# A change to a kernel

A Trainium2 kernel in raw Bass. Each change is traced through the code before it is run; then its result is given, and at the end why.

## The inputs

From the reference program:

~~~python
D_MODEL = 2048
BATCH = 1
SEQ = 256
DEPTH = 1
GLA_HEADS = 4
GLA_DK = D_MODEL // 2
GLA_DV = D_MODEL
GLA_HK = GLA_DK // GLA_HEADS
GLA_HV = GLA_DV // GLA_HEADS
GLA_RANK = 16
GLA_TAU = 16.0
GLA_CHUNK = 64
FOX_HEADS = 16
FOX_HD = D_MODEL // FOX_HEADS
FOX_BLOCK = 128
FOX_W = FOX_HEADS * FOX_HD
D_FF = 4 * D_MODEL
N_MOD = 6
EPS = 1e-6
IN_SIZES = (GLA_DK, GLA_DK, GLA_DV, GLA_DV, GLA_RANK,
            FOX_W, FOX_W, FOX_W, FOX_HEADS,
            D_MODEL, D_MODEL)
D_IN = 2 * GLA_DK + 2 * GLA_DV + GLA_RANK + 3 * FOX_W + FOX_HEADS + 2 * D_MODEL
kernel_name = "hybrid_gla_fox_adaln_block"
_drawn_inputs = setup_inputs
def setup_inputs(seed: int = 0) -> dict:
    key = jax.random.key(seed)
    ks = jax.random.split(key, 20)
    f32 = jnp.float32
    nrm = lambda k, shape, s: jax.random.normal(k, shape, f32) * s
    D = D_MODEL
    return {
        "x": nrm(ks[0], (BATCH, SEQ, D), 1.0),
        "c": nrm(ks[1], (BATCH, D), 1.0),
        "w_ada": nrm(ks[2], (DEPTH, D, N_MOD * D), 0.5 * D ** -0.5),
        "b_ada": nrm(ks[3], (DEPTH, N_MOD * D), 0.01),
        "g_norm1": 1.0 + nrm(ks[4], (DEPTH, D), 0.05),
        "w_in": nrm(ks[5], (DEPTH, D, D_IN), D ** -0.5),
        "w_gla_a_up": nrm(ks[6], (DEPTH, GLA_RANK, GLA_DK), GLA_RANK ** -0.5),
        "b_gla_a": 1.0 + nrm(ks[7], (DEPTH, GLA_DK), 0.5),
        "g_gla_out": 1.0 + nrm(ks[8], (DEPTH, GLA_HV), 0.05),
        "b_fox_f": 2.0 + nrm(ks[9], (DEPTH, FOX_HEADS), 1.0),
        "w_proj_gla": nrm(ks[10], (DEPTH, GLA_DV, D), GLA_DV ** -0.5),
        "w_proj_fox": nrm(ks[11], (DEPTH, FOX_W, D), FOX_W ** -0.5),
        "w_out": nrm(ks[12], (DEPTH, D, D), D ** -0.5),
        "g_norm2": 1.0 + nrm(ks[13], (DEPTH, D), 0.05),
        "w_ff1": nrm(ks[14], (DEPTH, D, D_FF), D ** -0.5),
        "w_ff2": nrm(ks[15], (DEPTH, D_FF, D), D_FF ** -0.5),
        "g_final": 1.0 + nrm(ks[16], (D,), 0.05),
    }
def setup_inputs(seed=0):
    import zlib
    import numpy as np
    out = dict(_drawn_inputs(seed))
    spreads = {}
    factors = {'b_ada': 3.465, 'g_norm1': 4.654, 'g_gla_out': 8.0, 'g_norm2': 8.0}
    for name, (base, spread) in spreads.items():
        noise = np.random.default_rng([zlib.crc32(name.encode()), seed]).standard_normal(out[name].shape)
        drawn = base * np.exp(spread * noise) if base else spread * noise
        out[name] = __import__('jax').numpy.asarray(drawn.astype(out[name].dtype))
    for name, factor in factors.items():
        out[name] = (out[name] * factor).astype(out[name].dtype)
    return out
~~~

## The kernel

This version passes the check below. Parts that the changes do not touch are left out, as marked.

~~~python
import concourse.bass as bass
from concourse import mybir
F32 = mybir.dt.float32
F32R = mybir.dt.float32r
ACT = mybir.ActivationFunctionType
ALU = mybir.AluOpType
AX_X = mybir.AxisListType.X
P = 128
D = 2048
S = 256
TT = S // P
KT = D // P
NB = 512
KU = 2
# ... lines 15 to 37 left out
SEC = {name: s for s, name in enumerate(NAME)}
TURN = {name: n for n, name in enumerate(name for name in NAME if name[0] in ("fq", "fk", "qk", "up"))}
# ... lines 40 to 45 left out
CHUNKS = (8, 8)
STARTS = [sum(CHUNKS[:_c]) for _c in range(len(CHUNKS))]
UNITS = [(name, (k0 + k) // KU) for k0, w in zip(STARTS, CHUNKS) for name in HEAD for k in range(0, w, KU)]
UNITS += [(name, u) for name in NAME[len(HEAD):] for u in range(UG)]
UNIT = {what: g for g, what in enumerate(UNITS)}
BANKS, USE = {}, {}
_used = [0] * 6
for _s, _name in enumerate(NAME):
    BANKS[_name] = (2 * _s, 2 * _s + 1) if _s < 3 else (0, 1) if _s % 2 else (2, 3)
    for _b in BANKS[_name]:
        _used[_b] += 1
    USE[_name] = _used[BANKS[_name][0]]
FRING = 14
FIRST = 2 * len(CHUNKS)
PIECE = []
for _n in range(FIRST):
    _rows = 8 // CHUNKS[_n // 2]
    PIECE += [(_n, _k, _rows) for _k in range(0, KT, _rows)]
PIECES = len(PIECE)
P_LAST = [max(p for p in range(PIECES) if PIECE[p][0] == n) for n in range(FIRST)]
P_0 = [0] + [p + 1 for p in P_LAST]
def full(p):
# ... lines 68 to 75 stand in the diff
LOADED, SPLIT, RUN = [0] * (PIECES + 1), [0] * (PIECES + 1), [0] * (PIECES + 1)
_g = 0
for _c, _units in enumerate(EARLY):
    _p0, _p1 = P_0[2 * _c + 2], P_LAST[2 * _c + 3] + 1
    for _i in range(_units):
        _g += 1
        _p = _p0 - 1 + _i * (_p1 - _p0) // _units
        _run = _p + 3 if _p + 3 < _p1 - 3 or _p + 3 > _p1 - 1 else _p1 - 1
        for _upto, _q in ((LOADED, _p), (SPLIT, max(_p + 2, _p0)), (RUN, max(_run, _p0 + 1))):
            for _r in range(_q, PIECES + 1):
                _upto[_r] = _g
ROW_G = _g
AHEAD = [1] + [sum(EARLY[:_c]) for _c in range(1, len(EARLY))] + [ROW_G + 1]
ADA0 = 2 * FIRST
# ... lines 90 to 96 left out
def pieces_done(m, k):
    return 2 * (PIECES + m * KT + k + 1)
# ... lines 99 to 119 left out
for _pos, (_kind, _what) in enumerate(STREAM):
    _loads = 2 if _kind == "g" and UNITS[_what][0][0] == "qk" else 1
    LANDED.append((LANDED[_pos - RING] if _pos >= RING else 0) + 16 * _loads)
def build(nc, x, c, w_ada, b_ada, g_norm1, w_in, w_gla_a_up, b_gla_a, g_gla_out, b_fox_f,
# ... lines 124 to 126 left out
    def region(size):
        offset[0] += size
        assert offset[0] <= nc.sbuf_usable_end, (offset[0], nc.sbuf_usable_end)
        return offset[0] - size
    def at(name, shape, off, dt=F32):
        return nc.alloc_sbuf_tensor_at(name, shape, dt, offset=off)
    def new(name, shape, dt=F32):
        size = 4
        for n in shape[1:]:
            size *= n
        return at(name, shape, region((size + 31) // 32 * 32), dt)
    raw = [new(f"raw{i}", [P, KU, NB]) for i in range(RING)]
    whi = [new(f"whi{i}", [P, KU, NB], F32R) for i in range(WRING)]
    wlo = [new(f"wlo{i}", [P, KU, NB], F32R) for i in range(WRING)]
    hT = new("hT", [P, KT, 2, S], F32R)
    ro = region(KT * 2 * S * 4)
    obT = at("obT", [P, KT, 2, S], ro, F32R)
    small = at("small", [P, KT, CH], ro)
    shi = at("shi", [P, KT, CH], ro + 4096, F32R)
    slo = at("slo", [P, KT, CH], ro + 8192, F32R)
    r1 = region(KT * 2 * S * 4)
# ... lines 148 to 152 left out
    rm = region(KT * S * 4)
    fq = at("fq", [P, 4, S], rm)
    fk = at("fk", [P, 4, S], rm + 4096)
    fv = at("fv", [P, TT, NB], rm + 8192)
    fs = at("fs", [P, 2, 3 * P], rm + 12288)
    qk_tok = at("qk_tok", [P, TT, NB], rm)
    mtok = at("mtok", [P, TT, D], rm)
    gate2 = at("gate2", [P, D], rm)
    gfin = at("gfin", [P, D], rm + 8192)
    gs = region(12288)
    gt = region(15360)
    gq, gk, gv, gg = ([at(n + "0", shape, r1 + 16384 + o)] + [at(n, shape, gs + o)] * 3
                      for n, shape, o in (("gq", [P, 2, S], 0), ("gk", [P, 2, S], 2048),
                                          ("gv", [P, TT, NB], 4096), ("gg", [P, TT, NB], 8192)))
    la = at("la", [P, TT, 2, NB], gs)
    fqk_tok = at("fqk_tok", [P, TT, NB], gs + 8192)
# ... lines 169 to 178 left out
    bih = at("bih", [P, 2 * NB], gs + 4096)
# ... lines 180 to 192 left out
    lft = at("lft", [P, TT, FH], gt + 13312)
    xl = at("xl", [P, TT, D], gs)
    gate1 = at("gate1", [P, D], gs + 16384)
    junk = at("junk", [P, NB], gs + 16384)
    rb = region(8192)
    bT = at("bT", [P, 8, S], rb)
    lm = at("lm", [P, TT, 2, NB], rb)
    gz = at("gz", [P, TT, NB], rb)
    mt = at("mt", [P, TT, NB], rb + 4096)
    t5 = at("t5", [P, TT, NB], rb)
    rt = at("rt", [P, TT, NB], rb + 4096)
    first = [at(f"first{i}", [P, 2 * NB], off) for i, off in enumerate(
        [rm + 4096 * i for i in range(4)] + [ro + 4096 * i for i in range(1, 8)] + [rb, rb + 4096, gs + 8192])]
    ident = new("ident", [P, P])
    ones = new("ones", [P, P])
    rmask = region(2 * P * 4)
# ... lines 209 to 215 stand in the diff
    modc = new("modc", [P, 4, KT])
    gcol = new("gcol", [P, 2, KT])
    cond = new("cond", [P, KT])
    vrow = at("vrow", [2 * KT, P], gs)
    ctmp = at("ctmp", [P, KT], gs + 512)
    ctm2 = at("ctm2", [P, KT], gs + 576)
    xs = at("xs", [P, 3, S], gs + 1024)
    cumc = new("cumc", [P, TT, FH])
    bf = new("bf", [CH, 1])
    neghalf = new("neghalf", [P, 2])
    nst = new("nst", [P, 6, 2])
    nsq = new("nsq", [P, 4, TT])
    fst = new("fst", [P, 2, 6])
    ps = [nc.alloc_psum_tensor(f"ps{i}", [P, 512], F32) for i in range(8)]
# ... lines 230 to 241 left out
    s_fraw = [nc.alloc_semaphore(f"s_fraw{i}") for i in range(FRING)]
# ... lines 243 to 254 left out
    s_cond = nc.alloc_semaphore("s_cond")
# ... lines 256 to 258 left out
    s_rrow = nc.alloc_semaphore("s_rrow")
    s_xg = nc.alloc_semaphore("s_xg")
    s_ya = nc.alloc_semaphore("s_ya")
    s_yo = nc.alloc_semaphore("s_yo")
    s_nms = nc.alloc_semaphore("s_nms")
    s_ny = nc.alloc_semaphore("s_ny")
    s_nr = nc.alloc_semaphore("s_nr")
    s_xna = nc.alloc_semaphore("s_xna")
    s_xnd = nc.alloc_semaphore("s_xnd")
# ... lines 268 to 273 stand in the diff
    s_hl = nc.alloc_semaphore("s_hl")
    s_ada = nc.alloc_semaphore("s_ada")
    s_modmm = nc.alloc_semaphore("s_modmm")
    s_mod = nc.alloc_semaphore("s_mod")
    s_hi = nc.alloc_semaphore("s_hi")
    s_lo = nc.alloc_semaphore("s_lo")
    s_pe = nc.alloc_semaphore("s_pe")
    s_bank = nc.alloc_semaphore("s_bank")
    s_bk = [nc.alloc_semaphore(f"s_bk{i}") for i in range(6)]
# ... lines 283 to 308 left out
    s_p = nc.alloc_semaphore("s_p")
# ... lines 310 to 343 left out
    def source(g):
# ... lines 345 to 353 left out
        if what == "down":
            k0 = KT * (it // 4) + KU * u
            return [wf2_v[:, k0:k0 + KU, NB * (it % 4):NB * (it % 4) + NB]]
# ... lines 357 to 369 left out
    with nc.Block() as block:
        @block.sync
        def _(sp):
            def load_bias(ag, col):
                if ag:
                    sp.wait_ge(s_ada, pieces_done(ag - 1, 0))
                sp.dma_start(bi[0:1, :], b_ada[0:1, col:col + 2 * NB]).then_inc(s_bi, 16)
            def load_first(p):
                n, k, rows = PIECE[p]
                w = CHUNKS[n // 2] * P
                col = STARTS[n // 2] * P + (0 if n % 2 else D)
                if p == P_0[n]:
                    if n:
                        sp.wait_ge(s_ada, 2 * (P_0[n - 1] + 1))
                    sp.dma_start(bih[0:1, 0:w], b_ada[0:1, col:col + w]).then_inc(s_bih, 16)
# ... lines 385 to 390 stand in the diff
                kind, what = STREAM[pos]
                if kind == "a" and what[1] == 0:
                    load_bias(what[0], ADA_COL[what[0]])
                if pos >= RING:
                    kind_, what_ = STREAM[pos - RING]
                    if kind_ == "g":
                        sp.wait_ge(s_lo, what_ + 1)
                    else:
                        sp.wait_ge(s_ada, pieces_done(*what_))
                r = raw[pos % RING]
                if kind == "a":
                    m, k = what
                    sp.dma_start(r[:].rearrange("p k n -> p (k n)"), w_ada_v[:, k, ADA_COL[m]:ADA_COL[m] + 2 * NB]
                                 ).then_inc(s_raw[pos % RING], 16)
                else:
                    parts = source(what)
                    n = NB // len(parts)
                    for a, src in enumerate(parts):
                        sp.dma_start(r[:, :, a * n:a * n + n], src).then_inc(s_raw[pos % RING], 16)
            sp.dma_start(x_in[:], x_v).then_inc(s_x, 16)
            sp.wait_ge(s_init, 1)
            loaded = 0
            for p in range(PIECES):
                load_first(p)
                while loaded < LOADED[p]:
                    load(loaded)
                    loaded += 1
            for pos in range(ROW_G, len(STREAM)):
                if pos == G_FOX:
                    sp.wait_ge(s_zero, 1)
                    sp.dma_start(small[:, :, 0:RANK], w_in_v[:, :, C_LOW:C_LOW + RANK]).then_inc(s_small, 16)
                    sp.dma_start(small[:, :, 32:32 + FH], w_in_v[:, :, C_FL:C_FL + FH]).then_inc(s_small, 16)
                load(pos)
            for h in range(2):
                half = slice(h * (D // 2), (h + 1) * (D // 2))
                for t, done in enumerate((s_yo, s_ya)):
                    sp.wait_ge(done, h + 1)
                    sp.dma_start(out_v[:, t, half], xl[:, t, half]).then_inc(s_out, 16)
            sp.wait_ge(s_out, 16 * 2 * TT)
        @block.gpsimd
        def _(pool):
# ... lines 432 to 434 left out
            nc.gpsimd.memset(ones[:], 1.0).then_inc(s_ones, 1)
# ... lines 436 to 451 left out
                nc.gpsimd.affine_select(out=fm[:, b * P:b * P + P], in_=fm[:, b * P:b * P + P],
                                        compare_op=ALU.is_ge, fill=-1e30, base=0,
                                        pattern=[[-1, P]], channel_multiplier=1).then_inc(s_mask, 1)
            pool.wait_ge(s_mask, 6)
            nc.gpsimd.memset(tri16[0:CH, CH:P], 0.0).then_inc(s_mask, 1)
            def norm_pow(r):
                pool.wait_ge(s_nms, r + 1)
                nc.gpsimd.tensor_tensor(nst[:, 2, :], nst[:, 1, :], neghalf[:], ALU.pow).then_inc(s_ny, 1)
            def gla_pow(h):
# ... lines 461 to 466 stand in the diff
            for h in range(4):
                gla_pow(h)
            norm_pow(1)
            norm_pow(2)
        @block.scalar
        def _(act):
            act.dma_start(cond[:], c[0].rearrange("(p k) -> p k", k=KT)).then_inc(s_c, 16)
            act.dma_start(vrow[0:KT, :], g_norm1[0].rearrange("(k n) -> k n", n=P)).then_inc(s_vrow, 16)
            act.dma_start(vrow[KT:2 * KT, :], g_norm2[0].rearrange("(k n) -> k n", n=P)).then_inc(s_vrow, 16)
            act.wait_ge(s_c, 16)
            nc.scalar.activation(ctmp[:], cond[:], ACT.Exp, scale=-1.0).then_inc(s_ce, 1)
# ... lines 478 to 481 left out
            def norm1_hi(kt):
                act.wait_ge(s_acol, sum(k0 <= kt for k0 in STARTS))
                nc.scalar.activation(hT[:, kt, 0, :], xT[:, kt, :], ACT.Identity, scale=gcol[:, 0, kt:kt + 1],
                                     bias=modc[:, 0, kt:kt + 1]).then_inc(s_hh, 1)
            def hi(g):
                if g >= NG:
                    return
                act.wait_ge(s_raw[POS_G[g] % RING], landed(POS_G[g]))
                if g >= WRING:
                    act.wait_ge(s_pe, g - WRING + 1)
                nc.scalar.activation(whi[g % WRING][:], raw[POS_G[g] % RING][:], ACT.Copy).then_inc(s_hi, 1)
            act.wait_ge(s_nr, 4)
            nc.scalar.activation(xn[:, 1, :], x_in[:, 1, :], ACT.Copy, scale=nst[:, 5, 1:2]).then_inc(s_xna, 1)
            act.wait_ge(s_xna, 1)
            for n in range(8):
                t, b = n // 4, n % 4
                act.wait_ge(s_xt, n + 1)
                nc.scalar.activation(xT[:, 4 * b:4 * b + 4, t * P:t * P + P],
                                     ps[b][:].rearrange("p (k n) -> p k n", k=4), ACT.Copy).then_inc(s_xte, 1)
            split = 0
            for n, (k0, w) in enumerate(zip(STARTS, CHUNKS)):
                for g in range(split, AHEAD[n]):
                    hi(g)
                split = max(split, AHEAD[n])
                for kt in range(k0, k0 + w):
                    norm1_hi(kt)
                    if kt % 4 == 3 and w == 8:
                        hi(split)
                        split += 1
            ready_units = split
            def take(name, dst, func, scale=1.0):
                for h in range(2):
                    bank_done(act, name, h)
                    nc.scalar.activation(dst(h), ps[bank(name, h)][:], func, scale=scale
                                         ).then_inc(s_bk[bank(name, h)], 1)
            tok = lambda t_: lambda h: t_[:, h, :]
            def stage(name, dst):
                for t in range(TT):
                    bank_done(act, name, t)
                    nc.scalar.activation(dst[:, t, :], ps[bank(name, t)][:], ACT.Copy).then_inc(s_stage, 1)
            def take_turned(name, parts):
                for t in range(TT):
                    act.wait_ge(s_turn, TT * TURN[name] + t + 1)
                    for n, (dst, scale) in enumerate(parts):
                        m = 4 // len(parts)
                        i = nc.scalar.activation(
                            dst[:, :, t * P:t * P + P],
                            ps[bank(name, t)][:, n * m * P:(n + 1) * m * P].rearrange("p (k n) -> p k n", k=m),
                            ACT.Copy, scale=scale)
                    i.then_inc(s_bk[bank(name, t)], 1)
            def fox_stage(it, u):
                if u == 0 and it:
                    if it > 1:
                        act.wait_ge(s_pv, 4 * (it - 1))
                    take(("fv", it - 1), tok(fv), ACT.Copy)
# ... lines 537 to 546 left out
            def gla_stage(it, u):
                if u == 0 and it > 1:
                    if it > 2:
                        act.wait_ge(s_go, it - 1)
                    take(("gv", it - 1), tok(gv[it - 1]), ACT.Copy)
# ... lines 552 to 562 left out
            def small_hi():
                act.wait_ge(s_small, 32)
                act.wait_ge(s_zero, 1)
                nc.scalar.activation(shi[:], small[:], ACT.Copy).then_inc(s_shi, 1)
            f = slice(32, 32 + FH)
            def small_log():
# ... lines 569 to 571 left out
                nc.scalar.activation(ab[f, :], ab[f, :], ACT.Exp, scale=-1.0).then_inc(s_fa, 1)
            def decay_abs():
# ... lines 574 to 577 left out
                nc.scalar.activation(la[:], la[:], ACT.Exp, scale=-1.0).then_inc(s_aza, 1)
# ... lines 579 to 583 left out
            def decay_evac():
                for b in range(4):
                    act.wait_ge(s_bt, b + 1)
                    nc.scalar.activation(bT[:, 2 * b:2 * b + 2, :],
                                         ps[4 + b][:].rearrange("p (a n) -> p a n", a=2),
                                         ACT.Copy).then_inc(s_btd, 1)
            def fox_exp(n):
                act.wait_ge(s_max, 2 * n + 2)
                for b, sl in enumerate((slice(0, P), slice(P, 3 * P))):
# ... lines 593 to 595 left out
            def fox_norm(n):
                act.wait_ge(s_ri, n + 1)
                for b, sl in enumerate((slice(0, P), slice(P, 3 * P))):
                    nc.scalar.activation(fs[:, n % 2, sl], fs[:, n % 2, sl], ACT.Copy,
                                         scale=fst[:, n % 2, 4 + b:5 + b]).then_inc(s_p, 1)
            def fox_turned(n):
# ... lines 602 to 604 left out
                nc.scalar.activation(pT[:], ps[5][:, 0:3 * P], ACT.Copy).then_inc(s_ptc, 1)
# ... lines 606 to 614 left out
            def gla_exps(h):
# ... lines 616 to 620 left out
                nc.scalar.activation(ki[:], bh, ACT.Exp, scale=-1.0).then_inc(s_e, 1)
                act.wait_ge(s_bh, h + 1)
                nc.scalar.activation(kd[:], kd[:], ACT.Exp).then_inc(s_e, 1)
            def gla_attn(h):
# ... lines 625 to 629 left out
                for p0, p1, c0, c1 in ((0, CH, 0, 3 * P), (CH, P, CH, 2 * P), (CH, P, 2 * P + CH, 3 * P)):
                    nc.scalar.activation(amf[p0:p1, c0:c1], a3[p0:p1, c0:c1], ACT.Copy).then_inc(s_at, 1)
# ... lines 632 to 652 left out
            for g in range(ready_units - LEAD, G_FOX):
                hi(g + LEAD)
                if g == UNIT[("gg", 0), UG - 1] + 1:
                    take(("gg", 0), tok(gg[0]), ACT.Silu)
                if g == UNIT[("gv", 0), UG - 1] + 1:
                    take(("gv", 0), tok(gv[0]), ACT.Copy)
            for it in range(4):
                for u in range(24):
                    hi(G_FOX + 24 * it + u + LEAD)
# ... lines 662 to 685 left out
            for it in range(1, 4):
                for u in range(24):
                    hi(G_GLA + 24 * (it - 1) + u + LEAD)
# ... lines 689 to 704 left out
            def merged_hi(b, t):
                act.wait_ge(s_mtt, 2 * b + t + 1)
                nc.scalar.activation(hT[:, 4 * b:4 * b + 4, 0, t * P:t * P + P],
                                     ps[4 + t][:].rearrange("p (k n) -> p k n", k=4),
                                     ACT.Copy).then_inc(s_cvh, 1)
            for it in range(4):
                for u in range(32):
                    hi(G_MIX + 32 * it + u + LEAD)
# ... lines 713 to 733 left out
            def x2_evac(n):
                for t in range(TT):
                    act.wait_ge(s_xt, 8 + 2 * n + t + 1)
                    nc.scalar.activation(xT[:, 4 * n:4 * n + 4, t * P:t * P + P],
                                         ps[4 + t][:].rearrange("p (k n) -> p k n", k=4),
                                         ACT.Copy).then_inc(s_xte, 1)
            for u in range(32):
                hi(G_OUT + u + LEAD)
# ... lines 742 to 763 left out
            def ff_hi(n):
                b = n % 4
                for t in range(TT):
                    act.wait_ge(s_turn, TT * TURN["up", n] + t + 1)
                    nc.scalar.activation(oaT[:, 4 * b:4 * b + 4, 0, t * P:t * P + P],
                                         ps[bank(("up", n), t)][:].rearrange("p (k n) -> p k n", k=4),
                                         ACT.Copy).then_inc(s_acth, 1)
            for it in range(4):
                for u in range(64):
                    hi(G_FF + 64 * it + u + LEAD)
# ... lines 774 to 782 left out
            for h in range(2):
                half = slice(h * (D // 2), (h + 1) * (D // 2))
                nc.scalar.activation(xl[:, 1, half], xl[:, 1, half], ACT.Copy,
                                     scale=nst[:, 5, 1:2]).then_inc(s_ya, 1)
        @block.vector
        def _(dve):
            V = nc.vector
            dve.wait_ge(s_ce, 1)
            V.tensor_scalar(ctm2[:], ctmp[:], 1.0, None, ALU.add).then_inc(s_cd, 1)
# ... lines 792 to 794 left out
            V.tensor_tensor(cond[:], cond[:], ctmp[:], ALU.mult).then_inc(s_cond, 1)
            dve.wait_ge(s_vt, 1)
            V.tensor_copy(gcol[:], ps[3][:, 0:2 * KT].rearrange("p (a k) -> p a k", a=2)).then_inc(s_gcol, 1)
            dve.wait_ge(s_cond, 1)
            def norm_mean(count, s_in, out_sem, n):
                dve.wait_ge(s_in, count)
                V.tensor_scalar(nst[:, 1, :], nst[:, 0, :], 1.0 / n, EPS, ALU.mult, ALU.add).then_inc(out_sem, 1)
            def newton(s_seed, count, s_own, before):
                y, t1, t2, r_ = (nst[:, n, :] for n in (2, 3, 4, 5))
                dve.wait_ge(s_seed, count)
                V.tensor_tensor(t1, y, y, ALU.mult).then_inc(s_own, 1)
                dve.wait_ge(s_own, before + 1)
                V.tensor_tensor(t2, t1, nst[:, 1, :], ALU.mult).then_inc(s_own, 1)
                dve.wait_ge(s_own, before + 2)
                V.tensor_scalar(t1, t2, -0.5, 1.5, ALU.mult, ALU.add).then_inc(s_own, 1)
                dve.wait_ge(s_own, before + 3)
                V.tensor_tensor(r_, y, t1, ALU.mult).then_inc(s_own, 1)
                dve.wait_ge(s_own, before + 4)
            def part_sums(r):
                dve.wait_ge(s_nss, 2 + 8 * r)
                V.tensor_reduce(nst[:, 0, :], nsq[:].rearrange("p n t -> p t n"), AX_X, ALU.add).then_inc(s_nsum, 1)
                norm_mean(r, s_nsum, s_nms, D)
            def ada_first(p):
                n, k, rows = PIECE[p]
                w = CHUNKS[n // 2] * P
                a, b = first[p % FRING], acch[:, n % 2, :]
                dve.wait_ge(s_fraw[p % FRING], 16 * (p // FRING + 1))
                if p == P_0[n]:
                    dve.wait_ge(s_bih, n * 16 + 16)
                    if n > 1:
# ... lines 825 to 831 stand in the diff
                if rows == 1:
                    c = slice(0 if full(p) else NB, 2 * NB)
                    V.scalar_tensor_tensor(b[:, c], a[:, c], cond[:, k:k + 1], bih[:] if k == 0 else b[:, c],
                                           ALU.mult, ALU.add).then_inc(s_ada, 2)
                    return
                V.scalar_tensor_tensor(b[:, 0:w], a[:, 0:w], cond[:, k:k + 1], bih[:, 0:w] if k == 0 else b[:, 0:w],
                                       ALU.mult, ALU.add).then_inc(s_ada, 1 if full(p) else 2)
                if full(p):
                    dve.wait_ge(s_ada, 2 * p + 1)
                    V.scalar_tensor_tensor(b[:, 0:w], a[:, w:2 * w], cond[:, k + 1:k + 2], b[:, 0:w],
                                           ALU.mult, ALU.add).then_inc(s_ada, 1)
            def mod_first(n):
                dve.wait_ge(s_modmm, 2 * n + 2)
                w = CHUNKS[n // 2]
                c0 = STARTS[n // 2] + (0 if n % 2 else KT)
                flat = modc[:].rearrange("p a k -> p (a k)")
                V.tensor_scalar(flat[:, c0:c0 + w], ps[7][:, n % 2 * 8:n % 2 * 8 + w], 1.0, None, ALU.mult
                                ).then_inc(s_mod, 2)
            def norm1(c):
                mod_first(2 * c + 1)
                blk = slice(STARTS[c], STARTS[c] + CHUNKS[c])
                dve.wait_ge(s_mod, 4 * c + 4)
                V.scalar_tensor_tensor(gcol[:, 0, blk], modc[:, 1, blk], 1.0, gcol[:, 0, blk],
                                       ALU.add, ALU.mult).then_inc(s_acol, 1)
                dve.wait_ge(s_acol, c + 1)
                dve.wait_ge(s_xte, 8)
            def norm1_lo(k0, k1):
                for kt in range(k0, k1 + 1):
                    if kt < k1:
                        if kt > 2:
                            dve.wait_ge(s_hl, kt - 2)
                        V.tensor_scalar(xs[:, kt % 3, :], xT[:, kt, :], gcol[:, 0, kt:kt + 1], modc[:, 0, kt:kt + 1],
                                        ALU.mult, ALU.add).then_inc(s_ap, 1)
                    if kt > k0:
                        dve.wait_ge(s_hh, kt)
                        dve.wait_ge(s_ap, kt)
                        V.tensor_tensor(hT[:, kt - 1, 1, :], xs[:, (kt - 1) % 3, :],
                                        hT[:, kt - 1, 0, :].bitcast(F32), ALU.subtract).then_inc(s_hl, 1)
# ... lines 870 to 875 left out
            def norm1_chunk(c, split):
                for g in range(split, AHEAD[c]):
                    lo(g)
                split = max(split, AHEAD[c])
                norm1(c)
                for k0 in range(STARTS[c], STARTS[c] + CHUNKS[c], 4):
                    norm1_lo(k0, k0 + 4)
                    if CHUNKS[c] == 8:
                        lo(split)
                        split += 1
                return split
            split = 0
            for p in range(PIECES):
                ada_first(p)
                if p == 5:
                    norm_mean(2, s_nss, s_nms, D)
                if p == 8:
                    newton(s_ny, 1, s_nr, 0)
                    V.tensor_scalar(xn[:, 0, :], x_in[:, 0, :], nst[:, 5, 0:1], None, ALU.mult).then_inc(s_xnd, 1)
                for n in range(0, FIRST, 2):
                    if p == P_LAST[n] + 2:
                        mod_first(n)
                for c in range(len(CHUNKS) - 1):
                    if p == P_0[2 * c + 2]:
                        split = norm1_chunk(c, split)
                while split < SPLIT[p]:
                    lo(split)
                    split += 1
            split = norm1_chunk(len(CHUNKS) - 1, split)
            def ada(g):
# ... lines 906 to 910 left out
                if k == 0:
                    dve.wait_ge(s_bi, m * 16 + 16)
                    dve.wait_ge(s_modmm, mods_before(m))
                else:
                    dve.wait_ge(s_ada, pieces_done(m, k - 1))
                V.scalar_tensor_tensor(acc[:], raw[pos % RING][:].rearrange("p k n -> p (k n)"), cond[:, k:k + 1],
                                       acc[:] if k else bi[:], ALU.mult, ALU.add).then_inc(s_ada, 2)
            def mod(g):
# ... lines 919 to 921 left out
                dve.wait_ge(s_modmm, mods_before(m) + h + 1)
                if m < GATE1:
                    c0 = (2 + m // 2) * KT + m % 2 * 8
                    flat = modc[:].rearrange("p a k -> p (a k)")
                    i = V.tensor_scalar(flat[:, c0:c0 + 8], ps[7][:, 0:8], 1.0, None, ALU.mult)
                else:
                    dst = gate1 if m < 6 else gate2
                    c0 = (m % 2 * 2 + h) * NB
                    i = V.tensor_scalar(dst[:, c0:c0 + NB], ps[7][:], 1.0, None, ALU.mult)
# ... lines 931 to 935 left out
            def small_join():
# ... lines 937 to 939 left out
                V.tensor_tensor(sm[:], ps[4][0:CH, 0:S], tsm[:], ALU.add).then_inc(s_smd, 1)
# ... lines 941 to 944 left out
                V.tensor_scalar(sm[f, :], sm[f, :], bf[f, 0:1], None, ALU.add).then_inc(s_fz, 1)
# ... lines 946 to 961 left out
            def forget_cums():
# ... lines 963 to 965 left out
                V.tensor_scalar(nct[:], ps[6][0:FH, 0:S], -1.0, None, ALU.mult).then_inc(s_fcd, 1)
                dve.wait_ge(s_ones, 1)
                V.tensor_copy(ones_r[:], ones[0:2, :])
# ... lines 969 to 973 left out
            def fox_scores(n):
                dve.wait_ge(s_qk, n + 1)
                for b, sl in enumerate(halves):
                    V.scalar_tensor_tensor(fs[:, n % 2, sl], ps[4][:, sl], cumc[:, b, n:n + 1],
                                           fm[:, sl], ALU.add, ALU.add).then_inc(s_S, 1)
                for b, sl in enumerate(halves):
# ... lines 980 to 985 left out
            def fox_out(n):
                dve.wait_ge(s_pv, n + 1)
                o = ps[6][:, 0:S]
                V.tensor_scalar(obT[:, n, 0, :], o, 1.0, None, ALU.mult).then_inc(s_ob, 1)
# ... lines 990 to 1008 left out
            def gla_decayed(h):
# ... lines 1010 to 1012 left out
                V.tensor_tensor(qd[:], gq[h][:], ep[:], ALU.mult).then_inc(s_qd, 1)
                V.tensor_tensor(ki[:], gk[h][:], ki[:], ALU.mult).then_inc(s_qd, 1)
                V.tensor_tensor(kd[:], gk[h][:], kd[:], ALU.mult).then_inc(s_qd, 1)
                dve.wait_ge(s_qd, h * 5 + 1)
                last_ = ep[:].rearrange("p a (c t) -> p a c t", t=CH)[:, :, :, CH - 1:CH]
                for a in range(2):
                    i = V.tensor_tensor(qv1[:, a, :, :], qd[:, a, 2 * CH:4 * CH].rearrange("p (c t) -> p c t", t=CH),
                                        last_[:, a, 1:3, :].broadcast_to([P, 2, CH]), ALU.mult)
                i.then_inc(s_qd, 1)
                dve.wait_ge(s_qd, h * 5 + 4)
                V.tensor_tensor(qv2[:], qv1[:, :, 1, :], last_[:, :, 1, :].broadcast_to([P, 2, CH]),
                                ALU.mult).then_inc(s_qd, 1)
            def gla_mask(h):
                dve.wait_ge(s_at, h * 3 + 3)
                diag = am[:, 0:3:2, :]
                for n, (mask, op) in enumerate(((mhi, ALU.min), (mlo, ALU.max))):
                    V.tensor_tensor(diag, diag, mask[:].unsqueeze(1).broadcast_to([P, 2, P]), op).then_inc(s_am, 1)
                    dve.wait_ge(s_am, h * 2 + (n + 1))
            def gla_out(h):
# ... lines 1032 to 1035 left out
                for t in range(TT):
                    V.scalar_tensor_tensor(ot[:, t, :], ps[5 + t][:], nst[:, 5, t:t + 1], gout[:],
                                           ALU.mult, ALU.mult).then_inc(s_ot, 1)
                for t in range(TT):
                    dve.wait_ge(s_ot, h * 4 + (t + 1))
                    V.tensor_tensor(ot[:, t, :], ot[:, t, :], gg[h][:, t, :], ALU.mult).then_inc(s_ot, 1)
            def gla_split(h, t):
# ... lines 1043 to 1045 left out
                V.tensor_scalar(top, o, 1.0, None, ALU.mult).then_inc(s_oa, 1)
# ... lines 1047 to 1069 left out
            for g in range(split - LEAD, G_FOX):
# ... lines 1071 to 1101 left out
            def gated(what, it):
# ... lines 1103 to 1105 left out
                for t in range(TT):
                    bank_done(dve, name, t)
                    dve.wait_ge(s_bk[bank(gates, t)], emptied(gates))
                    dst = mtok[:, t, cols] if what == "ob" else mt[:, t, :]
                    V.tensor_tensor(dst, ps[bank(name, t)][:], gz[:, t, :], ALU.mult).then_inc(s_bk[bank(name, t)], 1)
                if what == "oa":
                    for t in range(TT):
                        dve.wait_ge(s_bk[bank(name, t)], emptied(name))
                        V.tensor_tensor(mtok[:, t, cols], mtok[:, t, cols], mt[:, t, :], ALU.add).then_inc(s_m, 1)
# ... lines 1115 to 1135 left out
            def residual(name, gate, n):
                cols = slice(NB * n, NB * n + NB)
                for t in range(TT):
                    bank_done(dve, name, t)
                    V.tensor_tensor(rt[:, t, :], ps[bank(name, t)][:], gate[:, cols], ALU.mult
                                    ).then_inc(s_bk[bank(name, t)], 1)
                dve.wait_ge(s_xl, 64)
                for t in range(TT):
                    dve.wait_ge(s_bk[bank(name, t)], emptied(name))
                    V.tensor_tensor(xl[:, t, cols], xl[:, t, cols], rt[:, t, :], ALU.add).then_inc(s_x2, 1)
            V.scalar_tensor_tensor(gcol[:, 1, :], modc[:, 3, :], 1.0, gcol[:, 1, :],
                                   ALU.add, ALU.mult).then_inc(s_acol, 1)
# ... lines 1148 to 1162 left out
            for t in range(TT):
                V.tensor_scalar(rdiag[:, t, :], ident[:], nst[:, 5, t:t + 1], None, ALU.mult).then_inc(s_rd, 1)
            dve.wait_ge(s_rrow, 1)
            dve.wait_ge(s_acol, len(CHUNKS) + 1)
            for k in range(KT + 1):
                if k < KT:
                    if k == 0 or k == 12:
                        dve.wait_ge(s_xte, 14 if k == 0 else 16)
                    V.scalar_tensor_tensor(xT[:, k, :], xT[:, k, :], gcol[:, 1, k:k + 1], ps[6][:, 0:S],
                                           ALU.mult, ALU.mult).then_inc(s_ap, 1)
                if k > 0:
                    dve.wait_ge(s_hh, KT + k)
                    V.scalar_tensor_tensor(obT[:, k - 1, 1, :], xT[:, k - 1, :], modc[:, 2, k - 1:k],
                                           obT[:, k - 1, 0, :].bitcast(F32), ALU.add,
                                           ALU.subtract).then_inc(s_hl, 1)
            def ff_sq(n):
                for t in range(TT):
                    dve.wait_ge(s_stage, TT * TURN["up", n] + t + 1)
                    V.tensor_tensor(t5[:, t, :], t5[:, t, :], t5[:, t, :], ALU.mult).then_inc(s_act, 1)
# ... lines 1182 to 1189 left out
            def final_gain(n):
# ... lines 1191 to 1193 left out
                V.tensor_tensor(xl[:, :, cols], xl[:, :, cols],
                                gfin[:, cols].unsqueeze(1).broadcast_to([P, TT, NB]), ALU.mult).then_inc(s_xg, 1)
# ... lines 1196 to 1216 left out
            for h in range(2):
                half = slice(h * (D // 2), (h + 1) * (D // 2))
                V.tensor_scalar(xl[:, 0, half], xl[:, 0, half], nst[:, 5, 0:1], None, ALU.mult).then_inc(s_yo, 1)
        @block.tensor
        def _(pe):
            T = nc.tensor
            def mod(g):
# ... lines 1224 to 1230 left out
                if m < GATE1:
                    for j in range(8):
                        i = T.matmul(ps[7][:, j:j + 1], acc[:, j * P:j * P + P], ones[:, 0:1], start=True, stop=True)
                else:
                    i = T.matmul(ps[7][:], ones[:], acc[:, h * NB:h * NB + NB], start=True, stop=True)
                i.then_inc(s_modmm, 1)
            def norm_turn(n):
# ... lines 1238 to 1241 left out
                for k in range(4):
                    i = T.transpose(ps[b][:, k * P:k * P + P],
                                    xn[:, t, (4 * b + k) * P:(4 * b + k + 1) * P], ident[:])
                i.then_inc(s_xt, 1)
            def x2_turn(n):
                for t in range(TT):
                    pe.wait_ge(s_x2, 2 * n + t + 1)
                    pe.wait_ge(s_xte, 8 + (2 * (n - 1) + t + 1 if n else 0))
                    for k in range(4):
                        i = T.transpose(ps[4 + t][:, k * P:k * P + P],
                                        xl[:, t, (4 * n + k) * P:(4 * n + k + 1) * P], ident[:])
# ... lines 1253 to 1261 stand in the diff
                k += rows - 1
                c0 = (rows - 1) * NB
                T.matmul(ps[6][0:1, :], cond[:, k:k + 1], first[p % FRING][:, c0:c0 + NB],
                         start=(p == p0), stop=(p == p1)).then_inc(s_adp, 1)
            def sum_first(n):
# ... lines 1267 to 1276 stand in the diff
                    pe.wait_ge(s_bk[bank(name, h)], USE[name] - 1)
            def turn(name, src):
                for t in range(TT):
                    if name[0] == "up":
                        pe.wait_ge(s_act, TT * name[1] + t + 1)
                    else:
                        pe.wait_ge(s_stage, TT * TURN[name] + t + 1)
                    for k in range(4):
                        i = T.transpose(ps[bank(name, t)][:, k * P:k * P + P], src[:, t, k * P:k * P + P], ident[:])
                    i.then_inc(s_turn, 1)
            def token_unit(name, u, src, ready=None):
# ... lines 1288 to 1290 left out
                for t in range(TT):
                    if u == 0:
                        bank_free(name, t)
                    for k in range(KU):
                        kt = KU * u + k
                        if ready:
                            ready(kt)
                        tk = slice(t * P, t * P + P)
                        for n, (hl, w) in enumerate(((0, whi), (0, wlo), (1, whi))):
                            i = T.matmul(ps[bank(name, t)][:], src[:, kt, hl, tk], w[sl][:, k, :],
                                         start=(kt == 0 and n == 0), stop=(kt == KT - 1 and n == 2))
# ... lines 1302 to 1307 left out
            T.transpose(ps[3][:, 0:2 * KT], vrow[:], ident[0:2 * KT, 0:2 * KT]).then_inc(s_vt, 1)
            pe.wait_ge(s_cond, 1)
            def row_unit(g):
# ... lines 1311 to 1313 left out
                token_unit(name, u, hT, lambda kt: pe.wait_ge(s_hl, kt + 1))
            run = 0
            for p in range(PIECES):
                ada_first(p)
                if p in P_LAST:
                    sum_first(P_LAST.index(p))
# ... lines 1320 to 1323 left out
                while run < RUN[p]:
# ... lines 1325 to 1328 left out
            def small_cols():
# ... lines 1330 to 1332 left out
                for k in range(KT):
                    T.matmul(ps[4][0:CH, :], shi[:, k, :], hT[:, k, :, :], start=(k == 0), stop=False,
                             skip_group_check=True)
                    i = T.matmul(ps[4][0:CH, 0:S], slo[:, k, :], hT[:, k, 0, :], start=False, stop=(k == KT - 1),
                                 skip_group_check=True)
                i.then_inc(s_smm, 1)
            def decay_logits():
# ... lines 1340 to 1343 left out
                for n in range(4):
                    t, a = n // 2, n % 2
                    T.matmul(ps[4 + n][:], gl[:, t * P:t * P + P], wup[:, a, :], start=True,
                             stop=True).then_inc(s_az, 1)
            def forget_turn():
# ... lines 1349 to 1351 left out
                for t in range(TT):
                    i = T.transpose(ps[7][:, t * FH:t * FH + FH], zm[32:32 + FH, t * P:t * P + P],
                                    ident[32:32 + FH, 32:32 + FH])
                i.then_inc(s_ft, 1)
            def forget_sums():
                pe.wait_ge(s_lft, 1)
                pe.wait_ge(s_mask, 7)
                T.matmul(ps[7][:, 32:48], tri[:], lft[:, 0, :], start=True, stop=True)
                T.matmul(ps[7][:, 48:64], ones[:], lft[:, 0, :], start=True, stop=False)
                T.matmul(ps[7][:, 48:64], tri[:], lft[:, 1, :], start=False, stop=True)
                T.matmul(ps[6][0:FH, 0:P], lft[:, 0, :], tri[:], start=True, stop=True)
                T.matmul(ps[6][0:FH, P:S], lft[:, 0, :], ones[:], start=True, stop=False)
                T.matmul(ps[6][0:FH, P:S], lft[:, 1, :], tri[:], start=False, stop=True).then_inc(s_fc, 1)
            def decay_sums():
# ... lines 1366 to 1368 left out
                for d in range(8):
                    for t in range(TT):
                        o = (d % 2) * S + t * P
                        i = T.matmul(ps[4 + d // 2][:, o:o + P], lav[:, t, d * P:d * P + P], tri16[:],
# ... lines 1373 to 1375 left out
            def fox_scores(n):
# ... lines 1377 to 1388 left out
                for b, (c0, keys) in enumerate(((0, P), (P, S))):
                    T.matmul(ps[4][:, c0:c0 + keys], fq[:, j, b * P:b * P + P], fk[:, j, 0:keys],
                             start=True, stop=False)
                    i = T.matmul(ps[4][:, c0:c0 + keys], ones_r[:], ncrow[:, n, 0:keys],
                                 start=False, stop=True)
                i.then_inc(s_qk, 1)
            def fox_turn(n):
# ... lines 1396 to 1398 left out
                for b in range(3):
                    i = T.transpose(ps[5][:, b * P:b * P + P], fs[:, n % 2, b * P:b * P + P], ident[:])
                i.then_inc(s_pt, 1)
            def fox_pv(n):
# ... lines 1403 to 1410 left out
                T.matmul(ps[6][:, 0:P], fv[:, 0, v], pT[:, 0:P], start=True, stop=True)
                T.matmul(ps[6][:, P:S], fv[:, 0, v], pT[:, P:2 * P], start=True, stop=False)
                T.matmul(ps[6][:, P:S], fv[:, 1, v], pT[:, 2 * P:3 * P], start=False, stop=True).then_inc(s_pv, 1)
# ... lines 1414 to 1423 left out
            def gla_scores(h):
# ... lines 1425 to 1430 left out
                for cc in range(NC):
                    r0 = (cc % 2) * CH
                    for q_ in range(cc, NC):
                        c0 = q_ * CH if cc < 2 else 3 * P - 4 * CH + q_ * CH
                        keys = kd if q_ > cc else ki
                        for a in range(2):
                            rhs = (ch(qd, a, q_) if q_ - cc < 2 else qv1[:, a, q_ - 2, :] if q_ - cc == 2
                                   else qv2[:, a, :])
                            i = T.matmul(ps[4][r0:r0 + CH, c0:c0 + CH], ch(keys, a, cc), rhs,
                                         start=(a == 0), stop=(a == 1))
                i.then_inc(s_ga, 1)
            def gla_values(h):
# ... lines 1443 to 1447 left out
                T.matmul(ps[5][:], am[:, 0, :], gv[h][:, 0, :], start=True, stop=True)
                T.matmul(ps[6][:], am[:, 1, :], gv[h][:, 0, :], start=True, stop=False)
                T.matmul(ps[6][:], am[:, 2, :], gv[h][:, 1, :], start=False, stop=True).then_inc(s_go, 1)
            def gla_turn(h):
                for t in range(TT):
                    pe.wait_ge(s_ot, h * 4 + (TT + t + 1))
                    for k in range(4):
                        i = T.transpose(ps[4 + t][:, k * P:k * P + P], ot[:, t, k * P:k * P + P], ident[:])
# ... lines 1456 to 1542 left out
            for u in range(32):
# ... lines 1544 to 1548 left out
                ready = (lambda kt: pe.wait_ge(s_cvl, 2 * (kt // 4) + 2)) if u < 8 else None
# ... lines 1550 to 1558 left out
            for it in range(4):
                for u in range(64):
# ... lines 1561 to 1563 left out
                    if u < 32:
                        ready = (lambda kt: pe.wait_ge(s_hl, KT + kt + 1)) if it == 0 and u < 8 else None
# ... lines 1566 to 1587 left out
~~~

## The check

Each version is built for the chip and then run in the instruction-level simulator with its race detector on. The run must end, and the outputs must be finite and agree with the reference within bounds. A version can fail by a data race, a semaphore race, a deadlock, NaN or inf, wrong values, a read of memory that it has not written, or a refusal by the build. The simulator fills memory that was never written with NaN and refuses most reads of bytes that still belong to an earlier tile. The race detector takes semaphore waits and drains, with what follows from them, as order. Queue order serves between TensorE's matmuls and transposes, except in the row-tile case below; on another engine it does not order a compute instruction's write after an earlier compute instruction's read, whatever the distance. It also counts as data races, when nothing orders them, two engines on one PSUM bank and 32-partition quadrant, reads included; two matmuls from different row tiles of one tiling mode into one bank and quadrant; and two Pool instructions in which different Q7 cores both read or both write the same 16 partitions, the cores being counted from each operand's start partition. A wait on an engine's compute instruction covers its earlier compute instructions. Most reads of SBUF or PSUM bytes last written under another tensor's name are refused, padding included.

## Change 1, to the kernel above

~~~diff
--- before.py
+++ after.py
@@ -68,8 +68,10 @@
     n, k, rows = PIECE[p]
     return p > P_LAST[n] - 2 or rows == 1 and k in (0, 7)
 def pieces_pe(p):
-    return sum(not full(m) for m in range(p + 1))
-def pe_group(n):
+    return sum(not full(m) for m in range(min(p + 1, P_0[2])))
+def pieces_pool(p):
+    return sum(not full(m) for m in range(P_0[2], p + 1))
+def shared(n):
     own = [p for p in range(P_0[n], P_LAST[n] + 1) if not full(p)]
     return own[0], own[-1]
 EARLY = (12,)
@@ -209,7 +211,9 @@
     mhi = at("mhi", [P, P], rmask)
     mlo = at("mlo", [P, P], rmask + P * 4)
     rdiag = at("rdiag", [P, TT, P], rmask)
-    acc = new("acc", [P, 2 * NB])
+    racc = region(2 * NB * 4)
+    acc = at("acc", [P, 2 * NB], racc)
+    accp = at("accp", [P, 2, NB], racc)
     rbi = region(2 * NB * 4)
     bi = at("bi", [P, 2 * NB], rbi)
     gout = new("gout", [P, HV])
@@ -268,6 +272,7 @@
     s_xt = nc.alloc_semaphore("s_xt")
     s_xte = nc.alloc_semaphore("s_xte")
     s_adp = nc.alloc_semaphore("s_adp")
+    s_app = nc.alloc_semaphore("s_app")
     s_acol = nc.alloc_semaphore("s_acol")
     s_ap = nc.alloc_semaphore("s_ap")
     s_hh = nc.alloc_semaphore("s_hh")
@@ -385,6 +390,8 @@
                 if p >= FRING:
                     sp.wait_ge(s_ada, 2 * (p - FRING + 1))
                     sp.wait_ge(s_adp, pieces_pe(p - FRING))
+                    if pieces_pool(p - FRING):
+                        sp.wait_ge(s_app, pieces_pool(p - FRING))
                 sp.dma_start(first[p % FRING][:].rearrange("p (k n) -> p k n", k=rows),
                              w_ada_v[:, k:k + rows, col:col + w]).then_inc(s_fraw[p % FRING], 16)
             def load(pos):
@@ -461,6 +468,25 @@
                 pool.wait_ge(s_gms, h + 1)
                 nc.gpsimd.tensor_tensor(nst[:, 2, :], nst[:, 1, :], neghalf[:], ALU.pow).then_inc(s_gy, 1)
             norm_pow(0)
+            def ada_first(p):
+                n, k, rows = PIECE[p]
+                if full(p):
+                    return
+                k += rows - 1
+                part = first[p % FRING][:, (rows - 1) * NB:rows * NB]
+                pool.wait_ge(s_fraw[p % FRING], 16 * (p // FRING + 1))
+                if p == shared(n)[0]:
+                    if n > 3:
+                        pool.wait_ge(s_modmm, 2 * n - 2)
+                    nc.gpsimd.tensor_scalar(accp[:, n % 2, :], part, cond[:, k:k + 1], None, ALU.mult
+                                            ).then_inc(s_app, 1)
+                else:
+                    pool.wait_ge(s_app, pieces_pool(p - 1))
+                    nc.gpsimd.scalar_tensor_tensor(accp[:, n % 2, :], part, cond[:, k:k + 1], accp[:, n % 2, :],
+                                                   ALU.mult, ALU.add).then_inc(s_app, 1)
+            pool.wait_ge(s_cond, 1)
+            for p in range(P_0[2], PIECES):
+                ada_first(p)
             pool.wait_ge(s_fcd, 4)
             nc.gpsimd.dma_start(ncrow[0:1, :, :], nch[:]).then_inc(s_rowcum, 16)
             nc.gpsimd.dma_start(ncrow[1:2, :, :], ncl[:]).then_inc(s_rowcum, 16)
@@ -825,7 +851,7 @@
                         dve.wait_ge(s_modmm, 2 * n - 2)
                 else:
                     dve.wait_ge(s_ada, 2 * p)
-                if p == P_LAST[n]:
+                if p == P_LAST[n] and n < 2:
                     dve.wait_ge(s_adp, pieces_pe(p))
                     V.tensor_tensor(b[0:1, 0:NB], ps[6][0:1, :], b[0:1, 0:NB], ALU.add).then_inc(s_row, 1)
                     dve.wait_ge(s_row, n + 1)
@@ -1253,9 +1279,9 @@
                     i.then_inc(s_xt, 1)
             def ada_first(p):
                 n, k, rows = PIECE[p]
-                if full(p):
+                if full(p) or n > 1:
                     return
-                p0, p1 = pe_group(n)
+                p0, p1 = shared(n)
                 pe.wait_ge(s_fraw[p % FRING], 16 * (p // FRING + 1))
                 if p == p0 and n:
                     pe.wait_ge(s_row, n)
@@ -1267,10 +1293,16 @@
                 pe.wait_ge(s_ada, 2 * (P_LAST[n] + 1))
                 if n > 1:
                     pe.wait_ge(s_mod, 2 * n - 2)
+                if n > 1:
+                    pe.wait_ge(s_app, pieces_pool(P_LAST[n]))
                 for j in range(CHUNKS[n // 2]):
                     c = n % 2 * 8 + j
+                    both = n > 1 and j < 4
                     i = T.matmul(ps[7][:, c:c + 1], acch[:, n % 2, j * P:j * P + P], ones[:, 0:1],
-                                 start=True, stop=True)
+                                 start=True, stop=not both)
+                    if both:
+                        i = T.matmul(ps[7][:, c:c + 1], accp[:, n % 2, j * P:j * P + P], ones[:, 0:1],
+                                     start=False, stop=True)
                 i.then_inc(s_modmm, 2)
             def bank_free(name, h):
                 if USE[name] > 1:
~~~

### Trace

1. The hunks in order.
   - Counting helpers: `pieces_pe` stops at `P_0[2]`, `pieces_pool` counts from there, and `pe_group` becomes `shared`.
   - Memory: `acc` moves to a named region `racc`; `accp` [P, 2, NB] aliases it.
   - Semaphore: `s_app` is added.
   - SP: the refill of `first` also waits on `s_app`.
   - Pool: a new `ada_first` reads `first` and `cond`, writes `accp` and increments `s_app`.
   - DVE: the row add from `ps[6]` runs only for n < 2.
   - PE: `ada_first` returns for n > 1, and `sum_first` adds `accp` into `ps[7]`.

2. Constants. `CHUNKS = (8, 8)` gives FIRST = 4 and rows = 1, with 16 pieces per n. PIECES = 64, P_LAST = [15, 31, 47, 63] and P_0 = [0, 16, 32, 48, 64]. `full` holds for k = 0 and 7 and for the last two, k = 14 and 15. Twelve pieces per n are shared, and `shared(2)` = (33, 45), `shared(3)` = (49, 61). The constant `pieces_pe(31)` = 24 equals the number of PE increments left, 12 for each of n = 0 and 1. `pieces_pool(47)` = 12 and `pieces_pool(63)` = 24.

3. Does the arithmetic cover every column once? With rows = 1, DVE takes `slice(0 if full(p) else NB, 2 * NB)`, so a shared piece leaves columns 0:512 to the helper. Pool reads `first[...][:, 0:512]` with `cond[:, k]`, since `k += rows - 1` adds 0. `accp[:, n % 2, :]` then holds twelve products per partition. `acch` holds bih and the four full pieces in the same columns; k = 0 is full, so they are initialised. The removed PE path summed over partitions at once and added into row 0; the new path sums over partitions later by the matmul with `ones[:, 0:1]`. The sums are equal up to fp32 rounding.

4. Pool chain. p = 33: wait `s_fraw[5]` ≥ 48, `tensor_scalar` writes all of `accp[:, 0, :]`, `s_app` = 1. p = 34: wait `s_app` ≥ 1, read and write `accp`, `s_app` = 2. p = 40 follows the full piece 39 (k = 7): `pieces_pool(39)` = 6, the count after pieces 33 to 38. p = 45 waits 11 and leaves 12. p = 49 writes half 1 with `tensor_scalar` and no wait on `s_app`; it touches no byte of half 0. p = 50 waits for `pieces_pool(49)` = 13. p = 61 leaves 24. `n > 3` never holds, and is not needed, as each half is used once. The Trainium skill's GPSIMD reference warns that consecutive Pool instructions are no barrier between cores; each accumulating step has its completion wait, and all operands start at partition 0, so every core stays on its own partitions.

5. Operand legality. Both Pool instructions have only SBUF operands; `cond[:, k:k+1]` is a [P, 1] fp32 scalar and the PSUM ban is not touched. Is `scalar_tensor_tensor` accepted on Pool? The Trainium skill does not say so for this form. It gives elementwise work on Pool as slow but available. Some risk remains here; nothing printed rules the operation out. In-place use names identical elements in and out.

6. Reads of `cond`. DVE's final multiply increments `s_cond`, and `pool.wait_ge(s_cond, 1)` precedes the loop. No printed line writes `cond` after that.

7. Ring reuse. At p = 46 SP waits `s_ada` ≥ 66, `s_adp` ≥ `pieces_pe(32)` = 24, and `pieces_pool(32)` = 0 skips the third wait; piece 32 is full, so Pool never reads it. p = 47 waits `s_app` ≥ 1, covering Pool's read of piece 33. p = 63 waits `pieces_pool(49)` = 13, covering Pool's read of 49. For p = 30, piece 16 is PE or DVE work and the Pool range is empty. Can a later load meet Pool's `s_fraw` wait early? Piece p + 14 loads only after Pool has passed p, so for a shared piece no overrun occurs.

8. Reuse of the `first` bytes after the pieces. Pool's last reads (up to piece 61) no longer pass through PE's `s_adp`. `sum_first(3)` waits `s_app` ≥ 24 and gives `s_modmm` = 8. `mod_first(3)` inside `norm1(1)` waits `s_modmm` ≥ 8, then DVE raises `s_acol` to 2. ACT waits for that in `norm1_hi(8)`, before `small_hi` writes `shi` over ring bytes and before `fv` and the like. DVE's own later writes to `rb`, `gs` and `rm` follow the same wait. The SP load of `small` covers ro to ro + 4096, while ring slots there start at ro + 4096. The suspicion closes on the printed writers.

9. The alias `acc`/`accp`: 2 * 512 * 4 = 4096 bytes, exactly `acc`'s size, so no growth. DVE first writes `acc` in `ada` after the piece loop, behind `norm1(1)`, so after `s_modmm` = 8; the matmuls that read `accp` are done and Pool's writes precede them through `s_app`. At k = 0 the instruction reads `bi`, not `acc`, and writes all 1024 columns, so no byte is read under the older name.

10. PE accumulation in `ps[7]`. For n = 2 and 3, j < 4: a `start=True, stop=False` matmul on column c, then `start=False` on the same column. The PSUM page says `first_mm` clears the bits of the whole bank and keeps data. The next j therefore clears bits of a finished column only, and the add lands right after its own start. j = 4..7 are single. The index `j * P` reaches 512, inside `accp`'s NB. The increment of 2 sits on the last matmul, j = 7, after the pairs.

11. `ps[7]` sharing with DVE. `sum_first(2)` waits `s_ada` ≥ 96, and `mod_first(1)` ran on DVE at p = 32. `sum_first(3)` waits `s_ada` ≥ 128 and `s_mod` ≥ 4, and `mod_first(2)` ran at p = 49. No simultaneous access arises.

12. The narrowed DVE add. For n < 2 it is unchanged: `s_adp` ≥ 12, then ≥ 24. `s_row` now ends at 2. PE's printed `wait_ge(s_row, n)` only reaches n = 1. A wait on `s_row` above 2 would hang, but no printed line has one. Later writes of `ps[6]` by PE follow `s_ada` ≥ 64 in `sum_first(1)`, which covers the n = 1 row read on DVE.

13. Progress. Pool needs `s_fraw`, its own `s_app` and `norm_pow(0)`, which needs `s_nms` ≥ 1 from DVE at p = 5. SP at p = 47 needs Pool at piece 33, loaded long before. DVE at p = 49 waits `s_modmm` ≥ 6, which needs `s_app` ≥ 12 from pieces up to 45, loaded by SP without DVE passing 49 (piece 45 needs `s_ada` ≥ 64). Pool's next old work waits for `s_fcd`, which comes after this phase. No cycle forms.

14. Weighing. No fault is found. The riskiest new access is Pool's read of the last ring slots, whose bytes later tensors reuse; `pe.wait_ge(s_app, pieces_pool(P_LAST[n]))`, followed by `s_modmm` in `mod_first(3)`, closes it. What remains is acceptance of `scalar_tensor_tensor` on Pool and waits in unprinted lines. The forecast is a pass.

Verdict before the run: it passes the check (chance of passing: 80 in 100).

### Result

The version was refused by the build.

~~~text
ValueError: I-1917: Engine Pool is invalid for TensorScalarPtr instruction. Must be DVE. A scalar_tensor_tensor runs only on the Vector engine (DVE), and the compiler refuses the program. Use nc.vector.scalar_tensor_tensor
  line 1617, in kernel: build(nc, *args)
  line 437, in build: @block.gpsimd
  line 489, in _: ada_first(p)
  line 485, in ada_first: nc.gpsimd.scalar_tensor_tensor(accp[:, n % 2, :], part, cond[:, k:k + 1], accp[:, n % 2, :],
~~~

## Trying a fix

The build refuses `nc.gpsimd.scalar_tensor_tensor`: it becomes a TensorScalarPtr instruction, which must be on DVE. Change 1 added that call in Pool's `ada_first`, line 485. The branch first builds at p = 34; p = 33 had already built `tensor_scalar` with `cond[:, k:k + 1]`, so that form passed the same stage. No other printed Pool call is of the refused kind. A repair can keep the accumulation on Pool, as a `tensor_scalar` product and a `tensor_tensor` sum, with room for the product and a completion wait between the two. Columns 0:512 of a shared `first` slot are read by Pool alone for n > 1, so the product can replace `part`; a new region would need space. The slot may be refilled only after the sum, so `s_app` should count two per piece.

~~~diff
--- before.py
+++ after.py
@@ -71,5 +71,5 @@
     return sum(not full(m) for m in range(min(p + 1, P_0[2])))
 def pieces_pool(p):
-    return sum(not full(m) for m in range(P_0[2], p + 1))
+    return 2 * sum(not full(m) for m in range(P_0[2], p + 1))
 def shared(n):
     own = [p for p in range(P_0[n], P_LAST[n] + 1) if not full(p)]
@@ -476,13 +476,16 @@
                 part = first[p % FRING][:, (rows - 1) * NB:rows * NB]
                 pool.wait_ge(s_fraw[p % FRING], 16 * (p // FRING + 1))
+                if pieces_pool(p - 1):
+                    pool.wait_ge(s_app, pieces_pool(p - 1))
                 if p == shared(n)[0]:
                     if n > 3:
                         pool.wait_ge(s_modmm, 2 * n - 2)
                     nc.gpsimd.tensor_scalar(accp[:, n % 2, :], part, cond[:, k:k + 1], None, ALU.mult
+                                            ).then_inc(s_app, 2)
+                else:
+                    nc.gpsimd.tensor_scalar(part, part, cond[:, k:k + 1], None, ALU.mult).then_inc(s_app, 1)
+                    pool.wait_ge(s_app, pieces_pool(p) - 1)
+                    nc.gpsimd.tensor_tensor(accp[:, n % 2, :], accp[:, n % 2, :], part, ALU.add
                                             ).then_inc(s_app, 1)
-                else:
-                    pool.wait_ge(s_app, pieces_pool(p - 1))
-                    nc.gpsimd.scalar_tensor_tensor(accp[:, n % 2, :], part, cond[:, k:k + 1], accp[:, n % 2, :],
-                                                   ALU.mult, ALU.add).then_inc(s_app, 1)
             pool.wait_ge(s_cond, 1)
             for p in range(P_0[2], PIECES):
~~~

Both remaining Pool forms are elementwise, and `s_app` totals 24 after piece 45 and 48 after piece 61, matching the doubled waits on SP and PE. The product overwrites bytes that DVE does not read, and SP refills a slot only after the sum. No memory is added. The new wait at p = 49 orders its increment of 2 after the sum of piece 45. What remains is a later build stage refusing the pointer scalar on Pool, or a race in left-out lines. Chance of passing: 82 in 100.

The patched version passed the check.

The passing run confirms that Pool accepts `tensor_scalar` with `cond[:, k:k + 1]` and a plain `tensor_tensor` add, and that the doubled `s_app` counts hold; the patched version was not run on a chip. It cures the fault and keeps the partial sum on Pool. Keeping it there was a choice that serves the change's aim, not something the refusal demands: the message itself names `nc.vector.scalar_tensor_tensor`. It gives up the fused instruction and the loaded values in `part`. The new wait at piece 49 was not tested alone.

## Why change 1 failed

The deciding rule is about the engine: a `scalar_tensor_tensor` belongs to DVE, wherever its operands lie and however well its accesses are ordered. The rule comes from the builder's message. Before the change these lines were safe because the fused calls printed stood on `V`, and the shared columns were summed by PE's matmuls into `ps[6]`. Pool had no part in that sum.

On a chip. The build refuses this version, so no program exists and nothing reaches a chip.

The trace in hindsight. Step 5 went wrong. It asked the deciding question, "Is `scalar_tensor_tensor` accepted on Pool?", and went on with "nothing printed rules the operation out". Acceptance was assumed from a general account of elementwise work on Pool, which does not show that this fused form is accepted.

The printed code held a hint, though not a proof: the fused calls printed outside the change are all `V.scalar_tensor_tensor`, while the printed Pool compute calls before it are `memset`, `affine_select` and `tensor_tensor`. Among the printed lines, the change was the first to put the fused form on Pool.

Steps 2, 4 and 8 hold in their counts: twelve shared pieces per n, `s_fraw[5]` ≥ 48 for piece 33, `pieces_pool(63)` = 24 and `s_modmm` = 8. In the patched version `pieces_pool(63)` is 48. Step 14 named the operation as a remaining risk but still ranked the ring reuse as the riskiest access.

To carry over. When a change puts a fused multiply-add on Pool, whichever engine did the work before, check that the builder accepts that exact instruction on Pool before tracing its ordering: `scalar_tensor_tensor` is refused there, while a `tensor_scalar` product and a plain `tensor_tensor` add were accepted in the patched version.
